# A change to a kernel

A Trainium2 kernel in Tile. Each change is traced through the code before it is run; then its result is given, and at the end why.

## The inputs

From the reference program:

~~~python
D_MODEL = 2048
BATCH = 1
SEQ = 512
DEPTH = 1
D_HGRN = D_MODEL // 2
HGRN_HEAD_DIM = 128
HGRN_HEADS = D_HGRN // HGRN_HEAD_DIM
D_CONV = D_MODEL - D_HGRN
D_MIX = D_HGRN + D_CONV
CONV_WIDTH = 3
CHUNK = 64
D_FF = -(-8 * D_MODEL // (3 * 256)) * 256
EPS = 1e-6
SPLIT_SIZES = (D_HGRN, D_HGRN, D_HGRN, D_HGRN, D_HGRN, D_CONV, D_CONV, D_CONV)
D_IN_PROJ = sum(SPLIT_SIZES)
SPLIT_OFFSETS = [int(o) for o in np.cumsum(SPLIT_SIZES)[:-1]]
kernel_name = "bidir_hgrn2_shortconv_hybrid"
_drawn_inputs = setup_inputs
def setup_inputs(seed: int = 0) -> dict:
    key = jax.random.key(seed)
    ks = jax.random.split(key, 12)
    f32 = jnp.float32
    nrm = lambda k, shape, fan_in: jax.random.normal(k, shape, f32) * (fan_in ** -0.5)
    return {
        "x": jax.random.normal(ks[0], (BATCH, SEQ, D_MODEL), f32),
        "attn_norm_w": 1.0 + 0.02 * jax.random.normal(ks[1], (DEPTH, D_MODEL), f32),
        "w_in": nrm(ks[2], (DEPTH, D_MODEL, D_IN_PROJ), D_MODEL),
        "lb_fwd": 0.1 * jax.random.normal(ks[3], (DEPTH, D_HGRN), f32),
        "lb_bwd": 0.1 * jax.random.normal(ks[4], (DEPTH, D_HGRN), f32),
        "hgrn_norm_w": 1.0 + 0.02 * jax.random.normal(ks[5], (DEPTH, D_HGRN), f32),
        "conv_w": nrm(ks[6], (DEPTH, CONV_WIDTH, D_CONV), CONV_WIDTH),
        "w_out": nrm(ks[7], (DEPTH, D_MIX, D_MODEL), D_MIX),
        "ffn_norm_w": 1.0 + 0.02 * jax.random.normal(ks[8], (DEPTH, D_MODEL), f32),
        "w_gate_up": nrm(ks[9], (DEPTH, D_MODEL, 2 * D_FF), D_MODEL),
        "w_down": nrm(ks[10], (DEPTH, D_FF, D_MODEL), D_FF),
        "final_norm_w": 1.0 + 0.02 * jax.random.normal(ks[11], (D_MODEL,), f32),
    }
def setup_inputs(seed=0):
    import zlib
    import numpy as np
    out = dict(_drawn_inputs(seed))
    spreads = {}
    factors = {'hgrn_norm_w': 7.588, 'ffn_norm_w': 4.744, 'final_norm_w': 2.903}
    for name, (base, spread) in spreads.items():
        noise = np.random.default_rng([zlib.crc32(name.encode()), seed]).standard_normal(out[name].shape)
        drawn = base * np.exp(spread * noise) if base else spread * noise
        out[name] = __import__('jax').numpy.asarray(drawn.astype(out[name].dtype))
    for name, factor in factors.items():
        out[name] = (out[name] * factor).astype(out[name].dtype)
    return out
~~~

## The kernel

This version passes the check below. Lines that stand in the diff are not repeated here, as marked.

~~~python
import math
from contextlib import ExitStack
import concourse.bass as bass
import concourse.tile as tile
from concourse import mybir
F32 = mybir.dt.float32
F32R = mybir.dt.float32r
I32 = mybir.dt.int32
AF = mybir.ActivationFunctionType
ALU = mybir.AluOpType
PSUM = bass.MemoryType.PSUM
DRAM = bass.MemoryType.DRAM
P = 128
T = 512
DM = 2048
KT = DM // P
NH = 8
NCV = 8
# ... lines 19 to 25 stand in the diff
    a = t[:]
    return bass.AP(a.tensor, a.offset + off, [list(a.ap[0])] + [list(d) for d in dims])
# ... lines 28 to 51 stand in the diff
        self.sm = c.tile([P, NSM], F32, name="sm")
# ... lines 53 to 148 stand in the diff
        ms = self.const.tile([P, 4], F32, tag="rs_ms", name=self.nm("ms"), bufs=2)
        nc.vector.tensor_scalar(out=ms[:, :g], in0=ps[:, :g], scalar1=1.0 / n, scalar2=EPS,
                                op0=ALU.mult, op1=ALU.add)
        rc = self.const.tile([P, 4], F32, tag="rs_rc", name=self.nm("rc"), bufs=2)
        nc.gpsimd.tensor_tensor(out=rc[:, :g], in0=ms[:, :g], in1=self.mhalf[:, :g], op=ALU.pow)
        diag = self.slot()
# ... lines 155 to 187 stand in the diff
                for g in range(4):
                    dims = [[2 * B, P // (2 * B)], [T + B, 2], [1, B]]
                    nc.tensor.matmul(ps[:, g * P:(g + 1) * P], kc[:, g * P:(g + 1) * P],
                                     vap(Qt, g * P, dims), start=True, stop=True)
# ... lines 192 to 198 stand in the diff
                    nc.tensor.matmul(ps[:, g * P:(g + 1) * P], Kt[:, d, g * P:(g + 1) * P],
                                     Qt[:, 1 - d, t * P:(t + 1) * P], start=True, stop=True)
                nc.scalar.copy(vap(A, P, [[1280, 2], [384, 2], [1, P]]),
# ... lines 202 to 208 stand in the diff
                        nc.tensor.matmul(ps[:, j * 256:(j + 1) * 256],
                                         Kt[:, d, s * P:(s + 1) * P],
                                         Qt[:, 1 - d, tq:tq + 256], start=True, stop=True)
                    nc.scalar.copy(A[:, 2 * d:2 * d + 2, tq:tq + 256],
                                   vap(ps, 0, [[256, 2], [1, 256]]))
# ... lines 214 to 308 stand in the diff
                                    scalar1=k.omlb[:, c:c + 1], scalar2=k.lb[:, c:c + 1],
# ... lines 310 to 426 stand in the diff
    c = np.ascontiguousarray
    cols = lambda v: np.asarray(v).reshape(-1, P).T
    x, w_in, w_out = np.asarray(x), np.asarray(w_in)[0], np.asarray(w_out)[0]
    wgu, wdn = np.asarray(w_gate_up)[0], np.asarray(w_down)[0]
    conv = np.asarray(conv_w)[0].reshape(3, 8, P).transpose(2, 1, 0).reshape(P, 24)
    small = np.concatenate([cols(attn_norm_w), cols(lb_fwd), cols(lb_bwd), cols(hgrn_norm_w), conv,
                            cols(ffn_norm_w), cols(final_norm_w)], axis=1)
    win = w_in.reshape(KT, P, 64, P)
    order = []
    for h in range(NH):
        order += [h, 8 + h, 16 + h, 32 + h]
# ... lines 438 to 444 stand in the diff
        "wi": c(wi),
        "wp": c(wp),
        "wo": c(w_out.reshape(KT, P, KT, P).transpose(2, 1, 0, 3).reshape(KT, P, DM)),
        "wg": c(wgu.reshape(KT, P, 2 * FT, P).transpose(2, 1, 0, 3).reshape(2 * FT, P, DM)),
        "wd": c(wdn.reshape(FT, P, KT, P).transpose(2, 1, 0, 3).reshape(KT, P, DFF)),
    }
def kernel(**inputs):
    import numpy as np
    import concourse.bacc as _bacc
    from concourse.bass_utils import run_bass_kernel_spmd as _run
    arrays = layout(**inputs)
    nc = _bacc.Bacc("TRN2", target_bir_lowering=False, num_devices=1)
    args = [nc.dram_tensor(n, a.shape, mybir.dt.from_np(a.dtype), kind="ExternalInput").ap()
            for n, a in arrays.items()]
    args.append(nc.dram_tensor("outT", (KT, P, T), F32, kind="ExternalOutput").ap())
    with tile.TileContext(nc) as tc:
        body(tc, *args)
    r = _run(nc, [arrays], core_ids=[0])
    got = r.results[0]["outT"]
    return np.ascontiguousarray(got.reshape(DM, T).T).reshape(1, T, DM)
~~~

## The check

Each version is built for the chip and then run in the instruction-level simulator with its race detector on. The run must end, and the outputs must be finite and agree with the reference within bounds. A version can fail by a data race, a semaphore race, a deadlock, NaN or inf, wrong values, a read of memory that it has not written, or a refusal by the build. The simulator fills memory that was never written with NaN and refuses most reads of bytes that still belong to an earlier tile. Tile gives a tile its slot at its first write; tiles of one tag take their slots in the order in which the code first writes them, while other ready work may be reordered; a deadlock over slots is found when the kernel is built. The race detector takes semaphore waits and drains, with what follows from them, as order. Queue order serves between TensorE's matmuls and transposes, except in the row-tile case below; on another engine it does not order a compute instruction's write after an earlier compute instruction's read, whatever the distance. It also counts as data races, when nothing orders them, two engines on one PSUM bank and 32-partition quadrant, reads included; two matmuls from different row tiles of one tiling mode into one bank and quadrant; and two Pool instructions in which different Q7 cores both read or both write the same 16 partitions, the cores being counted from each operand's start partition. A wait on an engine's compute instruction covers its earlier compute instructions. Most reads of SBUF or PSUM bytes last written under another tensor's name are refused, padding included.

## Change 1, to the kernel above

~~~diff
--- before.py
+++ after.py
@@ -19,7 +19,12 @@
 DFF = 5632
 FT = DFF // P
 EPS = 1e-6
-KBLOCKS = [7, 7, 7, 7, 6, 6, 4]
+KBLOCKS = [16, 16, 12]
+H = T // 2
+QW = 8 * P
+PRE = 4
+RAWB, HLB = 3, 4
+SPN, TPN, HPN = 41, 10, 18
 C_ATT, C_LBF, C_LBB, C_HN, C_CV, C_FFN, C_FIN = 0, 16, 24, 32, 40, 64, 80
 NSM = 96
 def vap(t, off, dims):
@@ -28,24 +33,21 @@
 class K:
     def __init__(self, ctx, tc):
         self.tc, self.nc, self.ctx = tc, tc.nc, ctx
-        pool = lambda *a, **k: ctx.enter_context(tc.tile_pool(*a, **k))
-        self.const = pool(name="const", bufs=1)
-        self.wp = pool(name="wp", bufs=2)
-        self.sp = pool(name="sp", bufs=60)
-        self.ps = pool(name="ps", bufs=4, space=PSUM)
-        self.dp = pool(name="dp", bufs=1, space=DRAM)
         self.n = 0
+        self.const = self.pool(ctx, "const", 1)
+        self.wp = self.pool(ctx, "wp", 3)
+        self.dp = self.pool(ctx, "dp", 1, DRAM)
+    def pool(self, ctx, name, bufs, space=None, **kw):
+        if space is not None:
+            kw["space"] = space
+        return ctx.enter_context(self.tc.tile_pool(name=name, bufs=bufs, **kw))
     def nm(self, s):
         self.n += 1
         return f"{s}_{self.n}"
-    def slot(self, dt=F32, shape=(P, T)):
-        return self.sp.tile(list(shape), dt, tag="s", name=self.nm("s"))
-    def gps(self):
-        return self.ps.tile([P, T], F32, tag="g", name=self.nm("g"), bufs=4)
-    def rps(self):
-        return self.ps.tile([P, T], F32, tag="r", name=self.nm("r"), bufs=3)
-    def mps(self):
-        return self.ps.tile([P, T], F32, tag="m", name=self.nm("m"), bufs=1)
+    def slot(self, dt=F32, pool=None):
+        return (pool or self.tp).tile([P, T], dt, tag="s", name=self.nm("s"))
+    def bank(self, tag):
+        return self.ps.tile([P, T], F32, tag=tag, name=self.nm(tag), bufs=self.banks[tag])
     def constants(self, small):
         nc = self.nc
         c = self.const
@@ -53,96 +55,103 @@
         nc.scalar.dma_start(out=self.sm, in_=small)
         self.ones = c.tile([P, P], F32, name="ones")
         nc.gpsimd.memset(self.ones, 1.0)
-        eq = []
+        self.ident = c.tile([P, P], F32, name="ident")
+        self.block_diag(self.ident, 1)
+        self.mhalf = c.tile([P, 4], F32, name="mhalf")
+        nc.vector.memset(self.mhalf, -0.5)
+    def block_diag(self, e, B):
+        nc = self.nc
+        n = P // B
+        nc.gpsimd.affine_select(e, self.ones, [[-B, n], [0, B]], ALU.is_ge, 0.0, 0, 1)
+        nc.gpsimd.affine_select(e, e, [[B, n], [0, B]], ALU.is_ge, 0.0, B - 1, -1)
+    def rec_constants(self, pool):
+        nc = self.nc
+        self.masks = []
+        prev = self.ident
         for lb in range(7):
-            B = 1 << lb
-            n = P // B
-            e = c.tile([P, P], F32, name=f"eq{B}")
-            pat = [[-B, n], [0, B]]
-            nc.gpsimd.affine_select(e, self.ones, pat, ALU.is_ge, 0.0, 0, 1)
-            pat = [[B, n], [0, B]]
-            nc.gpsimd.affine_select(e, e, pat, ALU.is_ge, 0.0, B - 1, -1)
-            eq.append(e)
-        eq.append(self.ones)
-        self.ident = eq[0]
-        self.masks = []
-        for lb in range(7):
-            m = c.tile([P, P], I32, name=f"mask{lb}")
-            nc.vector.tensor_tensor(out=m, in0=eq[lb + 1], in1=eq[lb], op=ALU.subtract)
+            if lb < 6:
+                e = pool.tile([P, P], F32, tag="eq", name=f"eq{lb}", bufs=2)
+                self.block_diag(e, 2 << lb)
+            else:
+                e = self.ones
+            m = pool.tile([P, P], I32, name=f"mask{lb}")
+            nc.vector.tensor_tensor(out=m, in0=e, in1=prev, op=ALU.subtract)
             self.masks.append(m)
-        self.mhalf = c.tile([P, 16], F32, name="mhalf")
-        nc.vector.memset(self.mhalf, -0.5)
-        d = c.tile([P, 16], F32, name="lb_d")
+            prev = e
+        d = pool.tile([P, 16], F32, name="lb_d")
         lb = self.sm[:, C_LBF:C_LBF + 16]
         nc.vector.tensor_tensor(out=d, in0=lb, in1=lb, op=ALU.subtract)
-        base = c.tile([P, 16], F32, name="lb_base")
+        base = pool.tile([P, 16], F32, name="lb_base")
         nc.vector.memset(base, math.e)
-        ex = c.tile([P, 16], F32, name="lb_e")
+        ex = pool.tile([P, 16], F32, name="lb_e")
         nc.gpsimd.tensor_tensor(out=ex, in0=base, in1=d, op=ALU.pow)
-        rs = c.tile([P, 16], F32, name="lb_r")
+        rs = pool.tile([P, 16], F32, name="lb_r")
         nc.vector.reciprocal(out=rs, in_=ex)
         nc.vector.tensor_tensor(out=ex, in0=ex, in1=rs, op=ALU.mult)
-        self.lb = c.tile([P, 16], F32, name="lb")
+        self.lb = pool.tile([P, 16], F32, name="lb")
         nc.vector.tensor_tensor(out=self.lb, in0=ex, in1=ex, op=ALU.subtract)
-        self.omlb = c.tile([P, 16], F32, name="omlb")
+        self.omlb = pool.tile([P, 16], F32, name="omlb")
         nc.vector.tensor_scalar(out=self.omlb, in0=self.lb, scalar1=-1.0, scalar2=1.0,
                                 op0=ALU.mult, op1=ALU.add)
-    def split(self, src, n, eng_hi=None):
-        nc = self.nc
-        hi = self.wp.tile([P, DM], F32R, tag="hi", name=self.nm("hi"))
-        lo = self.wp.tile([P, DM], F32R, tag="lo", name=self.nm("lo"))
-        nc.scalar.copy(hi[:, :n], src[:, :n])
-        nc.vector.tensor_tensor(out=lo[:, :n], in0=src[:, :n], in1=hi[:, :n].bitcast(F32),
-                                op=ALU.subtract)
+    def sub(self, out, a, b):
+        self.nc.vector.tensor_tensor(out=out, in0=a, in1=b, op=ALU.subtract)
+    def add(self, out, a, b):
+        self.nc.vector.tensor_tensor(out=out, in0=a, in1=b, op=ALU.add)
+    def mul(self, out, a, b):
+        self.nc.vector.tensor_tensor(out=out, in0=a, in1=b, op=ALU.mult)
+    def split(self, hi, lo, src):
+        self.nc.scalar.copy(hi, src)
+        self.sub(lo, src, hi.bitcast(F32))
+    def split_scaled(self, hi, lo, src, w):
+        self.nc.scalar.activation(hi, src, AF.Copy, scale=w)
+        self.nc.vector.scalar_tensor_tensor(out=lo, in0=src, scalar=w, in1=hi.bitcast(F32),
+                                            op0=ALU.mult, op1=ALU.subtract)
+    def hl(self, src, w=None, pool=None):
+        pool = pool or self.sp
+        hi, lo = self.slot(F32R, pool), self.slot(F32R, pool)
+        if w is None:
+            self.split(hi, lo, src)
+        else:
+            self.split_scaled(hi, lo, src, w)
         return hi, lo
-    def weights(self, dram, n=DM, pieces=1):
-        nc = self.nc
-        raw = self.wp.tile([P, DM], F32, tag="raw", name=self.nm("raw"))
-        hi = self.wp.tile([P, DM], F32R, tag="hi", name=self.nm("hi"))
-        lo = self.wp.tile([P, DM], F32R, tag="lo", name=self.nm("lo"))
+    def load(self, dram, n=DM, pieces=1):
+        raw = self.wp.tile([P, DM], F32, tag="raw", name=self.nm("raw"), bufs=RAWB)
         c = n // pieces
         for i in range(pieces):
             s = slice(i * c, (i + 1) * c)
-            nc.sync.dma_start(out=raw[:, s], in_=dram[:, s])
-            nc.scalar.copy(hi[:, s], raw[:, s])
-            nc.vector.tensor_tensor(out=lo[:, s], in0=raw[:, s], in1=hi[:, s].bitcast(F32),
-                                    op=ALU.subtract)
+            self.nc.sync.dma_start(out=raw[:, s], in_=dram[:, s])
+        return raw
+    def wsplit(self, src, n=QW, pieces=1):
+        hi = self.wp.tile([P, QW], F32R, tag="hi", name=self.nm("hi"), bufs=HLB)
+        lo = self.wp.tile([P, QW], F32R, tag="lo", name=self.nm("lo"), bufs=HLB)
+        c = n // pieces
+        for i in range(pieces):
+            s = slice(i * c, (i + 1) * c)
+            self.split(hi[:, s], lo[:, s], src[:, s])
         return hi, lo
-    def mm3(self, out, ahi, alo, bhi, blo, start, stop):
+    def weights(self, dram, n=DM, pieces=1):
+        raw = self.load(dram, n, pieces)
+        p = max(1, pieces * QW // n)
+        return [self.wsplit(raw[:, c:min(c + QW, n)], min(QW, n - c), p) for c in range(0, n, QW)]
+    def mm3(self, out, ahi, alo, bhi, blo, start, stop, **kw):
         mm = self.nc.tensor.matmul
-        mm(out, ahi, bhi, start=start, stop=False)
-        mm(out, ahi, blo, start=False, stop=False)
-        mm(out, alo, bhi, start=False, stop=stop)
-    def gemm(self, w, act, t0=0, tn=T, out=None):
-        hi, lo = w
-        ps = self.gps()
+        mm(out, ahi, bhi, start=start, stop=False, **kw)
+        mm(out, ahi, blo, start=False, stop=False, **kw)
+        mm(out, alo, bhi, start=False, stop=stop, **kw)
+    def gemm(self, ws, act, t0=0, tn=T):
+        ps = self.bank("g")
         n = len(act)
         for k in range(n):
-            s = slice(k * P, (k + 1) * P)
+            hi, lo = ws[k // 8]
+            s = slice((k % 8) * P, (k % 8 + 1) * P)
             ah, al = act[k]
             self.mm3(ps[:, :tn], hi[:, s], lo[:, s], ah[:, t0:t0 + tn], al[:, t0:t0 + tn],
                      k == 0, k == n - 1)
         return ps
-    def hl_scaled(self, src, w):
-        nc = self.nc
-        hi, lo = self.slot(F32R), self.slot(F32R)
-        nc.scalar.activation(hi, src, AF.Copy, scale=w)
-        nc.vector.scalar_tensor_tensor(out=lo, in0=src, scalar=w, in1=hi.bitcast(F32),
-                                       op0=ALU.mult, op1=ALU.subtract)
-        return hi, lo
-    def hl(self, src, pool=None):
-        nc = self.nc
-        if pool is None:
-            hi, lo = self.slot(F32R), self.slot(F32R)
-        else:
-            hi, lo = (pool.tile([P, T], F32R, tag="h", name=self.nm("h")) for _ in range(2))
-        nc.scalar.copy(hi, src)
-        nc.vector.tensor_tensor(out=lo, in0=src, in1=hi.bitcast(F32), op=ALU.subtract)
-        return hi, lo
     def rstd(self, sq, n, tn=T):
         nc = self.nc
         g = tn // P
-        ps = self.mps()
+        ps = self.bank("m")
         for i in range(g):
             nc.tensor.matmul(ps[:, i:i + 1], sq[:, i * P:(i + 1) * P], self.ones[:, 0:1],
                              start=True, stop=True)
@@ -155,33 +164,31 @@
         nc.vector.tensor_tensor(
             out=vap(diag, 0, [[P, g], [1, P]]), in0=vap(self.ident, 0, [[0, g], [1, P]]),
             in1=vap(rc, 0, [[1, g], [0, P]]), op=ALU.mult)
-        pb = self.mps()
+        pb = self.bank("m")
         nc.tensor.matmul(pb[:, :tn], self.ones, diag[:, :tn], start=True, stop=True)
         return rc, pb
-    def mul(self, out, a, b, eng=None):
-        (eng or self.nc.vector).tensor_tensor(out=out, in0=a, in1=b, op=ALU.mult)
-    def recurrence(self, h, q, Kt, T1, V):
+    def recurrence(self, q, Kt, T1, V, res):
         nc = self.nc
         rp = self.rp
         Qt = rp.tile([P, 2, T], F32, tag="Q", name=self.nm("Q"))
-        nc.vector.tensor_tensor(out=Qt[:, 0, :], in0=q, in1=T1[:, 1, :], op=ALU.mult)
-        nc.vector.tensor_tensor(out=Qt[:, 1, :], in0=q, in1=T1[:, 0, :], op=ALU.mult)
+        self.mul(Qt[:, 0, :], q, T1[:, 1, :])
+        self.mul(Qt[:, 1, :], q, T1[:, 0, :])
         A = rp.tile([P, 4, T], F32, tag="A", name=self.nm("A"))
         kd = self.slot()
-        nc.vector.tensor_tensor(out=kd, in0=Kt[:, 0, :], in1=Kt[:, 1, :], op=ALU.add)
+        self.add(kd, Kt[:, 0, :], Kt[:, 1, :])
         self.mul(kd, kd, q)
-        dc = self.mps()
+        dc = self.bank("m")
         for g in range(4):
             nc.tensor.matmul(dc[:, g:g + 1], kd[:, g * P:(g + 1) * P], self.ones[:, 0:1],
                              start=True, stop=True)
         Ad = vap(A, 0, [[T + P, 4], [1, P]])
-        nc.vector.tensor_tensor(out=Ad, in0=vap(self.ident, 0, [[0, 4], [1, P]]),
-                                in1=vap(dc, 0, [[1, 4], [0, P]]), op=ALU.mult)
+        self.mul(Ad, vap(self.ident, 0, [[0, 4], [1, P]]), vap(dc, 0, [[1, 4], [0, P]]))
+        yield
         Tl, n = T1, T
         for lb in range(9):
             B = 1 << lb
             if B < P:
-                ps = self.rps()
+                ps = self.bank("r")
                 kc = self.slot()
                 nc.scalar.copy(vap(kc, 0, [[2 * B, T // (2 * B)], [B, 2], [1, B]]),
                                vap(Kt, 0, [[2 * B, T // (2 * B)], [T + B, 2], [1, B]]))
@@ -192,7 +199,7 @@
                 nc.vector.copy_predicated(Ad, vap(self.masks[lb], 0, [[0, 4], [1, P]]),
                                           vap(ps, 0, [[P, 4], [1, P]]))
             elif B == P:
-                ps = self.rps()
+                ps = self.bank("r")
                 for g in range(4):
                     d = g % 2
                     t = g ^ 1
@@ -202,7 +209,7 @@
                                vap(ps, 0, [[256, 2], [128, 2], [1, P]]))
             else:
                 for d in range(2):
-                    ps = self.rps()
+                    ps = self.bank("r")
                     tq = 256 * (1 - d)
                     for j in range(2):
                         s = 2 * d + j
@@ -214,95 +221,155 @@
                 break
             np_ = T // (2 * B)
             kap = vap(Kt, 0, [[T + B, 2], [2 * B, np_], [1, B]])
-            nc.vector.tensor_tensor(out=kap, in0=kap, op=ALU.mult,
-                                    in1=vap(Tl, 1, [[n - 1, 2], [2, np_], [0, B]]))
+            self.mul(kap, kap, vap(Tl, 1, [[n - 1, 2], [2, np_], [0, B]]))
             qb = vap(Qt, 0, [[2 * B, np_], [1, B]])
-            nc.vector.tensor_tensor(out=qb, in0=qb, op=ALU.mult,
-                                    in1=vap(Tl, n + 1, [[2, np_], [0, B]]))
+            self.mul(qb, qb, vap(Tl, n + 1, [[2, np_], [0, B]]))
             qf = vap(Qt, T + B, [[2 * B, np_], [1, B]])
-            nc.vector.tensor_tensor(out=qf, in0=qf, op=ALU.mult,
-                                    in1=vap(Tl, 0, [[2, np_], [0, B]]))
+            self.mul(qf, qf, vap(Tl, 0, [[2, np_], [0, B]]))
             if B < P:
                 Tn = rp.tile([P, 2, n // 2], F32, tag=f"T{n // 2}", name=self.nm("T"))
-                nc.vector.tensor_tensor(out=Tn, in0=vap(Tl, 0, [[n, 2], [2, n // 2]]),
-                                        in1=vap(Tl, 1, [[n, 2], [2, n // 2]]), op=ALU.mult)
+                self.mul(Tn, vap(Tl, 0, [[n, 2], [2, n // 2]]), vap(Tl, 1, [[n, 2], [2, n // 2]]))
                 Tl, n = Tn, n // 2
-        po = self.rps()
+            yield
+        po = self.bank("r")
         for s in range(4):
             nc.tensor.matmul(po, V[s], A[:, s, :], start=(s == 0), stop=(s == 3))
-        return po
+        res.append(po)
+        yield
 def body(tc, xT, small, wi, wp, wo, wg, wd, out):
     with ExitStack() as ctx:
         k = K(ctx, tc)
-        main(k, xT, small, wi, wp, wo, wg, wd, out)
-def main(k, xT, small, wi, wp, wo, wg, wd, out):
+        k.constants(small)
+        k.sp = k.pool(ctx, "sp", SPN)
+        k.tp = k.pool(ctx, "tp", TPN)
+        k.ps = k.pool(ctx, "ps", 1, PSUM)
+        k.banks = {"g": 4, "r": 3, "m": 1}
+        x1d = k.dp.tile([KT, P, T], F32, name="x1d")
+        xnd = k.dp.tile([KT, P, H], F32, name="xnd")
+        md = k.dp.tile([KT, P, T], F32, name="md")
+        hd = k.dp.tile([FT, P, T], F32, name="hd")
+        mhl = mixer(k, ctx, xT, wi, wp, md)
+        xn, forms, pre = out_proj(k, xT, mhl, wo, x1d, xnd, wg)
+        gate_up(k, xn, forms, pre, wg, hd)
+        down(k, hd, x1d, wd, out)
+def mixer(k, ctx, xT, wi, wp, md):
     nc = k.nc
-    k.constants(small)
+    rctx = ExitStack()
+    k.rp = k.pool(rctx, "rp", 1)
+    k.rec_constants(k.rp)
     sm = k.sm
-    col = lambda c: sm[:, c:c + 1]
+    col = lambda i: sm[:, i:i + 1]
     hT = []
     ssum = k.slot()
-    wfirst = []
-    raw0 = [k.wp.tile([P, DM], F32, tag="raw", name=k.nm("raw")) for _ in range(1)]
+    raw = [k.wp.tile([P, DM], F32, tag="raw", name=k.nm("raw"), bufs=RAWB) for _ in range(2)]
+    w0 = []
     for kt in range(KT):
         xs = k.slot()
         nc.sync.dma_start(out=xs, in_=xT[kt])
-        if kt < 4:
-            nc.sync.dma_start(out=raw0[0][:, kt * T:(kt + 1) * T],
-                              in_=wi[0, 0, :, kt * T:(kt + 1) * T])
-        hT.append(k.hl_scaled(xs, col(C_ATT + kt)))
+        if kt % 2 == 0:
+            j = kt // 2
+            s = slice((j % 4) * T, (j % 4 + 1) * T)
+            nc.sync.dma_start(out=raw[j // 4][:, s], in_=wi[0, j // 4, :, s])
+        hT.append(k.hl(xs, col(C_ATT + kt)))
+        if kt % 2 == 0:
+            if kt % 4 == 0:
+                w0.append([k.wp.tile([P, QW], F32R, tag=t, name=k.nm(t), bufs=HLB) for t in ("hi", "lo")])
+            d = slice((j % 2) * T, (j % 2 + 1) * T)
+            k.split(w0[-1][0][:, d], w0[-1][1][:, d], raw[j // 4][:, s])
         if kt == 0:
             nc.gpsimd.tensor_tensor(out=ssum, in0=xs, in1=xs, op=ALU.mult)
         else:
             sq = k.slot()
             nc.scalar.activation(sq, xs, AF.Square)
             nc.gpsimd.tensor_tensor(out=ssum, in0=ssum, in1=sq, op=ALU.add)
-        if kt < 4:
-            if kt == 0:
-                w0h = k.wp.tile([P, DM], F32R, tag="hi", name=k.nm("hi"))
-                w0l = k.wp.tile([P, DM], F32R, tag="lo", name=k.nm("lo"))
-            s = slice(kt * T, (kt + 1) * T)
-            nc.scalar.copy(w0h[:, s], raw0[0][:, s])
-            nc.vector.tensor_tensor(out=w0l[:, s], in0=raw0[0][:, s], in1=w0h[:, s].bitcast(F32),
-                                    op=ALU.subtract)
-    rcol, rps = k.rstd(ssum, DM)
-    R = k.slot()
-    nc.scalar.copy(R, rps)
-    V = []
-    for g in range(2):
-        pss = [k.gps() for _ in range(4)]
-        for c in range(4):
-            w = (w0h, w0l) if (g == 0 and c == 0) else k.weights(wi[g, c])
-            for kk in range(4):
-                kt = 4 * c + kk
-                bh, bl = w[0][:, kk * T:(kk + 1) * T], w[1][:, kk * T:(kk + 1) * T]
-                for t in range(4):
-                    s = slice(t * P, (t + 1) * P)
-                    k.mm3(pss[t], hT[kt][0][:, s], hT[kt][1][:, s], bh, bl, kt == 0, kt == KT - 1)
+    RS = []
+    def values(g, w, first):
         vs = []
+        if first:
+            pss = [k.bank("g") for _ in range(4)]
+            order = [(kt, t) for kt in range(KT) for t in range(4)]
+        else:
+            two = [k.bank("g") for _ in range(2)]
+            pss = [two[t // 2] for t in range(4)]
+            order = [(kt, t) for t in range(4) for kt in range(KT)]
+        for kt, t in order:
+            hi, lo = w[kt // 4]
+            e = slice((kt % 4) * 256, (kt % 4 + 1) * 256)
+            s = slice(t * P, (t + 1) * P)
+            o = 0 if first else (t % 2) * 256
+            k.mm3(pss[t][:, o:o + 256], hT[kt][0][:, s], hT[kt][1][:, s], hi[:, e], lo[:, e],
+                  kt == 0, kt == KT - 1)
+        if first:
+            rcol, rps = k.rstd(ssum, DM)
+            R = k.slot(pool=k.sp)
+            nc.scalar.copy(R, rps)
+            rk = k.rp.tile([P, 4], F32, name="rk")
+            nc.vector.tensor_copy(out=rk, in_=rcol)
+            RS.extend([rk, R])
         for t in range(4):
-            v = k.slot()
-            nc.vector.tensor_scalar_mul(out=v, in0=pss[t], scalar1=rcol[:, t:t + 1])
+            o = 0 if first else (t % 2) * 256
+            v = k.rp.tile([P, 256], F32, tag="v", name=k.nm("v"), bufs=8)
+            nc.scalar.activation(v, pss[t][:, o:o + 256], AF.Copy, scale=RS[0][:, t:t + 1])
             vs.append(v)
-        V.append(vs)
-    mixed = []
-    def proj(i):
+        return vs
+    def proj(i, pool=None):
         ps = k.gemm(k.weights(wp[i]), hT)
-        z = k.slot()
-        k.mul(z, ps, R)
+        z = k.slot(pool=pool)
+        k.mul(z, ps, RS[1])
         return z
-    rctx = ExitStack()
-    k.rp = rctx.enter_context(k.tc.tile_pool(name="rp", bufs=1))
+    mixed = {}
+    mhl = []
+    def again(i):
+        if i in mixed:
+            m = mixed[i]
+        else:
+            m = k.slot()
+            nc.sync.dma_start(out=m, in_=md[i])
+        return k.hl(m, pool=k.hp if i < 9 else None)
+    def keep(i, m):
+        if i >= KT - 3:
+            mixed[i] = m
+        else:
+            nc.scalar.dma_start(out=md[i], in_=m)
+    def head_tail(h, po, gt):
+        o = k.slot()
+        nc.scalar.copy(o, po)
+        sq = k.slot()
+        nc.scalar.activation(sq, o, AF.Square)
+        _, pb = k.rstd(sq, P)
+        k.mul(o, o, pb)
+        m = o
+        nc.vector.scalar_tensor_tensor(out=m, in0=o, scalar=col(C_HN + h), in1=gt,
+                                       op0=ALU.mult, op1=ALU.mult)
+        keep(h, m)
+    pending = []
+    def advance(n):
+        while pending and n > 0:
+            gen = pending[0]
+            if next(gen, "end") == "end":
+                pending.pop(0)
+            n -= 1
+    def head_rest(h, q, Kt, T1, vs, gt):
+        res = []
+        yield from k.recurrence(q, Kt, T1, vs, res)
+        head_tail(h, res[0], gt)
+        yield
+    V = values(0, w0, True)
     for h in range(NH):
-        q = proj(4 * h)
+        hh = (h % 2) * P
+        vs = [v[:, hh:hh + P] for v in V]
+        q = proj(4 * h, k.sp)
         s = k.slot()
         nc.scalar.activation(s, q, AF.Sigmoid)
         k.mul(q, q, s)
+        advance(3)
         Kt = k.rp.tile([P, 2, T], F32, tag="K", name=k.nm("K"))
         T1 = k.rp.tile([P, 2, T], F32, tag="T512", name=k.nm("T1"))
         for d in range(2):
             z = proj(4 * h + 1 + d)
             c = d * 8 + h
+            if d == 0:
+                advance(100)
             nc.scalar.activation(T1[:, d, :], z, AF.Sigmoid)
             nc.scalar.activation(Kt[:, d, :], z, AF.Sigmoid, scale=-1.0)
             nc.vector.tensor_scalar(out=T1[:, d, :], in0=T1[:, d, :],
@@ -310,117 +377,225 @@
                                     op0=ALU.mult, op1=ALU.add)
             nc.vector.tensor_scalar_mul(out=Kt[:, d, :], in0=Kt[:, d, :],
                                         scalar1=k.omlb[:, c:c + 1])
-        gt = proj(4 * h + 3)
+        gt = proj(4 * h + 3, k.sp)
         s = k.slot()
         nc.scalar.activation(s, gt, AF.Sigmoid)
         k.mul(gt, gt, s)
-        hh = (h % 4) * P
-        po = k.recurrence(h, q, Kt, T1, [v[:, hh:hh + P] for v in V[h // 4]])
-        o = k.slot()
-        nc.scalar.copy(o, po)
-        sq = k.slot()
-        nc.scalar.activation(sq, o, AF.Square)
-        _, pb = k.rstd(sq, P)
-        k.mul(o, o, pb)
-        m = k.slot()
-        nc.vector.scalar_tensor_tensor(out=m, in0=o, scalar=col(C_HN + h), in1=gt,
-                                       op0=ALU.mult, op1=ALU.mult)
-        mixed.append(m)
-    for c in range(NCV):
-        b = proj(32 + 3 * c)
-        cg = proj(32 + 3 * c + 1)
-        hc = proj(32 + 3 * c + 2)
-        u = k.rp.tile([P, T + 2], F32, tag="u", name=k.nm("u"), bufs=2)
+        pending.append(head_rest(h, q, Kt, T1, vs, gt))
+        advance(3)
+        if h % 2 == 1 and h < NH - 1:
+            V = values((h + 1) // 2, [x for j in range(2) for x in k.weights(wi[(h + 1) // 2, j])], False)
+            advance(4)
+    for j in range(NCV):
+        b = proj(32 + 3 * j)
+        advance(3)
+        cg = proj(32 + 3 * j + 1)
+        advance(3)
+        hc = proj(32 + 3 * j + 2)
+        advance(3)
+        u = k.const.tile([P, T + 2], F32, tag="u", name=k.nm("u"), bufs=1)
         nc.vector.memset(u[:, 0:1], 0.0)
         nc.vector.memset(u[:, T + 1:T + 2], 0.0)
         k.mul(u[:, 1:T + 1], cg, hc)
-        w = [col(C_CV + 3 * c + j) for j in range(3)]
-        y = k.slot()
+        w = [col(C_CV + 3 * j + i) for i in range(3)]
+        y = k.slot(pool=k.sp if 8 + j >= KT - 3 else None)
         nc.vector.tensor_scalar_mul(out=y, in0=u[:, 0:T], scalar1=w[0])
-        for j in (1, 2):
-            nc.vector.scalar_tensor_tensor(out=y, in0=u[:, j:T + j], scalar=w[j], in1=y,
+        for i in (1, 2):
+            nc.vector.scalar_tensor_tensor(out=y, in0=u[:, i:T + i], scalar=w[i], in1=y,
                                            op0=ALU.mult, op1=ALU.add)
         k.mul(y, y, b)
-        mixed.append(y)
-    rctx.close()
-    hp = k.ctx.enter_context(k.tc.tile_pool(name="hp", bufs=14, reuse_waits="tile"))
-    mhl = [k.hl(m) for m in mixed]
-    x1d = k.dp.tile([KT, P, T], F32, name="x1d")
-    h2 = []
-    ssum = k.slot()
-    for e in range(KT):
-        w = k.weights(wo[e])
-        xs = k.slot()
-        nc.sync.dma_start(out=xs, in_=xT[e])
-        ps = k.gemm(w, mhl)
-        x1 = k.slot()
-        nc.vector.tensor_tensor(out=x1, in0=ps, in1=xs, op=ALU.add)
-        nc.scalar.dma_start(out=x1d[e], in_=x1)
-        h2.append(k.hl_scaled(x1, col(C_FFN + e)))
-        if e == 0:
-            nc.scalar.activation(ssum, x1, AF.Square)
-        else:
-            sq = k.slot()
-            nc.scalar.activation(sq, x1, AF.Square)
-            nc.vector.tensor_tensor(out=ssum, in0=ssum, in1=sq, op=ALU.add)
-    _, rps = k.rstd(ssum, DM)
-    R2 = k.slot()
-    nc.scalar.copy(R2, rps)
+        keep(8 + j, y)
+        if j == 1:
+            advance(100)
+            rctx.close()
+            k.hp = k.pool(ctx, "hp", HPN, reuse_waits="tile")
+        if j >= 1:
+            while len(mhl) < min(9, 2 * j):
+                mhl.append(again(len(mhl)))
+    while len(mhl) < KT:
+        mhl.append(again(len(mhl)))
+    return mhl
+def norm_rows(k, ssum):
+    _, pb = k.rstd(ssum, DM, H)
+    R = k.slot()
+    k.nc.scalar.copy(R[:, :H], pb[:, :H])
+    return R[:, :H]
+def out_proj(k, xT, mhl, wo, x1d, xnd, wg):
+    nc = k.nc
+    xn = []
+    F = {}
+    pre = {}
+    def form(name, j, src, pool=None):
+        f = k.slot(F32R, pool or k.sp)
+        k.split(f[:, :H], f[:, H:], src)
+        F[name, j] = (f[:, :H], f[:, H:])
+    def scale(h, R):
+        for kt in [j + 8 * i for j in range(8) for i in range(2)]:
+            x = xn[h][kt]
+            nc.vector.scalar_tensor_tensor(out=x, in0=x, scalar=k.sm[:, C_FFN + kt:C_FFN + kt + 1],
+                                           in1=R, op0=ALU.mult, op1=ALU.mult)
+            yield kt, x
+    for h in range(2):
+        ts = slice(h * H, (h + 1) * H)
+        pairs = [k.slot(pool=k.sp) for _ in range(8)]
+        xn.append([pairs[kt % 8][:, (kt // 8) * H:(kt // 8 + 1) * H] for kt in range(KT)])
+        ssum = k.slot()[:, :H]
+        for e in range(KT):
+            ws = k.weights(wo[e])
+            xs = k.slot()[:, :H]
+            nc.sync.dma_start(out=xs, in_=xT[e, :, ts])
+            ps = k.gemm(ws, mhl, h * H, H)
+            x1 = xn[h][e]
+            k.add(x1, ps[:, :H], xs)
+            nc.scalar.dma_start(out=x1d[e, :, ts], in_=x1)
+            if e == 0:
+                nc.scalar.activation(ssum, x1, AF.Square)
+            else:
+                sq = k.slot()[:, :H]
+                nc.scalar.activation(sq, x1, AF.Square)
+                k.add(ssum, ssum, sq)
+        if h == 0:
+            for kt, x in scale(0, norm_rows(k, ssum)):
+                nc.scalar.dma_start(out=xnd[kt], in_=x)
+                form(("b11", "b21")[kt // 8], kt % 8, x)
+    for f in range(2):
+        pre[f] = first_products(k, F, wg, f)
+    R = norm_rows(k, ssum)
+    for kt, x in scale(1, R):
+        if kt >= 8:
+            j = kt - 8
+            n = 0
+            tmp = k.slot()
+            t1, t2 = tmp[:, :H], tmp[:, H:]
+            old = k.slot()
+            b12, b22, b11, b21 = xn[1][j], xn[1][kt], old[:, :H], old[:, H:]
+            nc.sync.dma_start(out=b11, in_=xnd[j])
+            nc.sync.dma_start(out=b21, in_=xnd[kt])
+            pl = k.hp if j < 3 else None
+            p3 = k.hp if j < 4 else None
+            k.sub(t1, b12, b11)
+            form("t1", j, t1, p3)
+            k.sub(t2, b22, t1)
+            form("t2", j, t2, p3)
+            form("b22", j, b22, p3)
+            k.sub(b12, b22, b12)
+            form("t3", j, b12, pl)
+            k.sub(b21, b21, t2)
+            form("t4", j, b21, pl)
+            if j % 2 == 1 and len(pre) < PRE:
+                pre[len(pre)] = first_products(k, F, wg, len(pre))
+    return xn, F, pre
+def product(k, ps, w, F, name, start, stop):
+    for j in range(8):
+        s = slice(j * P, (j + 1) * P)
+        bh, bl = F[name, j]
+        k.mm3(ps[:, :H], w[0][:, s], w[1][:, s], bh, bl, start and j == 0, stop and j == 7,
+              skip_group_check=True)
+def first_products(k, F, wg, f):
+    raw = k.load(wg[f])
+    w11 = k.wsplit(raw[:, :QW])
+    w12 = k.wsplit(raw[:, QW:])
+    a = k.bank("r")
+    product(k, a, w11, F, "b11", True, False)
+    keep = k.slot()
+    k.nc.scalar.copy(keep[:, :H], a[:, :H])
+    product(k, a, w12, F, "b21", False, True)
+    k.nc.scalar.copy(keep[:, H:], a[:, :H])
+    return keep
+def gate_up(k, xn, F, pre, wg, hd):
+    nc = k.nc
+    for f in range(FT):
+        r1 = k.load(wg[f])
+        r2 = k.load(wg[FT + f])
+        a11, a12, a21, a22 = r1[:, :QW], r1[:, QW:], r2[:, :QW], r2[:, QW:]
+        b, d = k.bank("g"), k.bank("g")
+        S = k.wp.tile([P, QW], F32, tag="S", name=k.nm("S"), bufs=2)
+        cc = k.slot()
+        c1, c5 = cc[:, :H], cc[:, H:]
+        if f in pre:
+            c1, g1 = pre[f][:, :H], pre[f][:, H:]
+        else:
+            a = k.bank("r")
+            w = k.wsplit(a11)
+            product(k, a, w, F, "b11", True, False)
+            nc.scalar.copy(c1, a[:, :H])
+        k.add(S, a21, a22)
+        w = k.wsplit(S)
+        product(k, d, w, F, "t1", True, False)
+        nc.scalar.copy(c5, d[:, :H])
+        if f not in pre:
+            w = k.wsplit(a12)
+            product(k, a, w, F, "b21", False, True)
+            g1 = a[:, :H]
+        k.sub(S, S, a11)
+        w = k.wsplit(S)
+        product(k, b, w, F, "t2", True, False)
+        e = k.slot()
+        k.add(e[:, :H], c1, b[:, :H])
+        k.sub(a21, a11, a21)
+        w = k.wsplit(a21)
+        product(k, b, w, F, "t3", False, False)
+        k.add(e[:, H:], c1, b[:, :H])
+        k.sub(S, a12, S)
+        w = k.wsplit(S)
+        product(k, d, w, F, "b22", False, True)
+        w = k.wsplit(a22)
+        product(k, b, w, F, "t4", False, True)
+        s = k.slot()
+        u = k.slot()
+        nc.scalar.activation(s[:, :H], g1, AF.Sigmoid)
+        k.mul(s[:, :H], s[:, :H], g1)
+        g2 = e[:, :H]
+        k.add(g2, g2, d[:, :H])
+        nc.scalar.activation(s[:, H:], g2, AF.Sigmoid)
+        k.mul(s[:, H:], s[:, H:], g2)
+        k.add(u[:, H:], e[:, H:], c5)
+        k.add(u[:, :H], c1, b[:, :H])
+        k.mul(u, u, s)
+        nc.scalar.dma_start(out=hd[f], in_=u)
+def down(k, hd, x1d, wd, out):
+    nc = k.nc
     acc = []
+    f0 = 0
+    for nb in KBLOCKS:
+        hid = []
+        for i in range(nb):
+            t = k.slot()
+            nc.sync.dma_start(out=t, in_=hd[f0 + i])
+            hid.append(k.hl(t, pool=k.hp if i < 9 else None))
+        w = [wd[d, :, f0 * P:(f0 + nb) * P] for d in range(KT)]
+        if f0 + nb == FT:
+            for h in range(2):
+                last(k, w, nb, hid, acc, out, h)
+        else:
+            for d in range(KT):
+                if f0 == 0:
+                    t = k.slot(pool=k.sp)
+                    nc.sync.dma_start(out=t, in_=x1d[d])
+                    acc.append(t)
+                ps = k.gemm(k.weights(w[d], nb * P), hid)
+                k.add(acc[d], acc[d], ps)
+        f0 += nb
+def last(k, w, nb, hid, acc, out, h):
+    nc = k.nc
+    ts = slice(h * H, (h + 1) * H)
+    ssum = k.slot()[:, :H]
     for d in range(KT):
-        a = k.slot()
-        nc.sync.dma_start(out=a, in_=x1d[d])
-        acc.append(a)
-    f0 = 0
-    for nb in KBLOCKS[:]:
-        last = f0 + nb == FT
-        hid = []
-        for f in range(f0, f0 + nb):
-            g = k.gemm(k.weights(wg[f]), h2)
-            u = k.gemm(k.weights(wg[FT + f]), h2)
-            gs = k.slot()
-            k.mul(gs, g, R2)
-            sg = k.slot()
-            nc.scalar.activation(sg, gs, AF.Sigmoid)
-            k.mul(gs, gs, sg)
-            us = k.slot()
-            k.mul(us, u, R2)
-            k.mul(us, us, gs)
-            hid.append(k.hl(us, hp))
-        dw = wd[:, :, f0 * P:(f0 + nb) * P]
-        if not last:
-            for d in range(KT):
-                ps = k.gemm(k.weights(dw[d], nb * P), hid)
-                nc.vector.tensor_tensor(out=acc[d], in0=acc[d], in1=ps, op=ALU.add)
-        else:
-            final(k, dw, nb, hid, acc, out)
-        f0 += nb
-def final(k, dw, nb, hid, acc, out):
-    nc = k.nc
-    HN = T // 2
-    for hf in range(2):
-        t0 = hf * HN
-        ts = slice(t0, t0 + HN)
-        ssum = k.slot()
-        for d in range(KT):
-            ps = k.gemm(k.weights(dw[d], nb * P), hid, t0, HN)
-            nc.vector.tensor_tensor(out=acc[d][:, ts], in0=acc[d][:, ts], in1=ps[:, :HN], op=ALU.add)
-            if d == 0:
-                nc.scalar.activation(ssum[:, :HN], acc[d][:, ts], AF.Square)
-            else:
-                sq = k.slot()
-                nc.scalar.activation(sq[:, :HN], acc[d][:, ts], AF.Square)
-                nc.vector.tensor_tensor(out=ssum[:, :HN], in0=ssum[:, :HN], in1=sq[:, :HN], op=ALU.add)
-        _, pb = k.rstd(ssum, DM, HN)
-        R = k.slot()
-        nc.scalar.copy(R[:, :HN], pb[:, :HN])
-        for d in range(KT):
-            o = k.slot()
-            nc.vector.scalar_tensor_tensor(out=o[:, :HN], in0=acc[d][:, ts],
-                                           scalar=k.sm[:, C_FIN + d:C_FIN + d + 1],
-                                           in1=R[:, :HN], op0=ALU.mult, op1=ALU.mult)
-            eng = nc.sync if d % 2 else nc.scalar
-            eng.dma_start(out=out[d, :, ts], in_=o[:, :HN])
+        ps = k.gemm(k.weights(w[d], nb * P), hid, h * H, H)
+        a = acc[d][:, ts]
+        k.add(a, a, ps[:, :H])
+        if d == 0:
+            nc.scalar.activation(ssum, a, AF.Square)
+        else:
+            sq = k.slot()[:, :H]
+            nc.scalar.activation(sq, a, AF.Square)
+            k.add(ssum, ssum, sq)
+        nc.scalar.activation(a, a, AF.Copy, scale=k.sm[:, C_FIN + d:C_FIN + d + 1])
+    _, pb = k.rstd(ssum, DM, H)
+    for d in range(KT):
+        a = acc[d][:, ts]
+        k.mul(a, a, pb[:, :H])
+        (nc.sync if d % 2 else nc.scalar).dma_start(out=out[d, :, ts], in_=a)
 def layout(x, attn_norm_w, w_in, lb_fwd, lb_bwd, hgrn_norm_w, conv_w, w_out, ffn_norm_w,
            w_gate_up, w_down, final_norm_w):
     import numpy as np
@@ -438,7 +613,7 @@
     for j in range(NCV):
         order += [40 + j, 48 + j, 56 + j]
     wp = win[:, :, order, :].transpose(2, 1, 0, 3).reshape(56, P, DM)
-    wi = w_in[:, 3072:4096].reshape(4, 4, P, 2, T).transpose(3, 0, 2, 1, 4).reshape(2, 4, P, DM)
+    wi = w_in[:, 3072:4096].reshape(2, 8, P, 4, 256).transpose(3, 0, 2, 1, 4).reshape(4, 2, P, DM)
     return {
         "xT": c(x[0].T).reshape(KT, P, T),
         "small": c(small),
~~~

### Trace

1. Diff in order.
- Constants: `KBLOCKS = [16, 16, 12]`, `H`=256, `QW`=1024, pool counts 41, 10, 18.
- `K.__init__`: pools built through `pool()`, `slot` defaults to `tp`, and `bank(tag)` serves PSUM.
- Constants: identity and ones stay in `const`; masks, `eq` (bufs 2) and lb tiles move to `rp`; `mhalf` is [P,4].
- `load`/`wsplit`/`weights`: raw is 2048 wide, hi/lo are 1024 wide.
- `gemm` indexes `ws[k // 8]`; `recurrence` becomes a generator.
- `mixer`: values in 4 groups of 256 columns, heads advanced in steps, conv `u` in `const`, mixed rows through DRAM `md`.
- `out_proj`, `first_products`, `gate_up`: two token halves and a seven-product block scheme.
- `down`/`last`: hidden rows through DRAM `hd`.
- `layout`: `wi` becomes (4,2,P,DM).

2. Space, in bytes per partition. wp: raw 3×8192=24576, hi 4×4096=16384, lo 16384, S 2×4096=8192, sum 65536. sp 41×2048=83968, tp 20480. const: 384+512+512+16+32+32+2056=3544. Sum 173528. rp: Q 4096, A 8192, K 4096, T512 4096, T256 to T4 4064, masks 3584, eq 1024, six lb tiles 384, rk 16, v 8×1024=8192, sum 37744. Total 211272; 208 KiB is 212992. Rounding every small tile up to 128 bytes adds about 1.3 KiB, giving about 212608. `hp` is 18×2048=36864, below the closed `rp`. It fits, narrowly. The Trainium skill gives about 208 KiB usable. PSUM: 4+3+1=8 banks.

3. Masks. lb=0: `eq0` (B=2) minus ident; lb=1: B=4 minus `eq0`; lb=2 takes slot 0, whose last reader was lb=1. lb=6: ones minus B=64. The same differences as before.

4. `wi` layout: row index is a·1024+b·128+p, column g·256+c, so `wi[g, j]` holds at b·256+c the row block 8j+b. `w[kt // 4]` with offset `(kt % 4) * 256` matches. First load: kt=0 gives j=0, raw[0] 0:512; kt=2 gives 512:1024, both into w0[0]; kt=14 gives j=7, raw[1] 1536:2048 into w0[3]. Four hi and four lo tiles equal `HLB`.

5. Does a second `start=True` in one bank damage values? For g≥1 the order is t-major: t=0 finishes all 16 kt in columns 0:256, then t=1 starts in 256:512. The Trainium skill's PSUM page says the first matmul's flag clears bits, not data, across the bank. The t=0 group is already closed, so its data stand. In the first call four groups interleave, but each has its own bank.

6. Generators against single-buffered `rp`. Steps per head: 1, then 8 yields (lb 0..7), 1 for `po`, 1 for the tail. `Kt`/`T1` of head h+1 are named before `advance(100)` but first written by `nc.scalar.activation(T1[:, d, :]...` after it, so head h has been emitted in full by then. V: 8 slots, generations of 4; the third generation is written at h=3, and head 1 was drained at h=2. Head 7: three steps at the end, nine in conv j=0, and `advance(100)` at j=1 precedes `rctx.close()`. After that no line reads `rp`: R is in `sp`, `u` in `const`.

7. `sp` slots, 41. Mixer: hT 32, R 1, q/gt overlap 3, at most 36; last conv: 33+3 y=36. The seven late `again` pairs (14) follow every `proj`, so hT slots are free to release. out_proj: 14+8+16=38 in half 0; half 1 asks 8 more while 3 are free, and the other 5 come from half-0 pairs whose accessors all come earlier. Scaling half 1: mhl gone, 16+8 pairs; hp takes 12 (t1, t2, b22 for j<4) plus 6 (t3, t4 for j<3) = 18 exactly. sp takes 2 at j=3 and 5 at each of j=4..7, 22 in all, while pairs leave one per j; end 38. down: 14+16=30, and the next block's 14 need old hid slots, freed by earlier gemms. No cycle.

8. `tp` slots, 10. Conv: b, cg, hc, y plus o, sq, diag and one m. out_proj: 4 keeps, R, tmp, old = 7. gate_up: 4 pre plus cc, e, s, u = 8. raw has 3: r1, r2, next r1; next r2 waits only on earlier work.

9. Algebra. t1=B12−B11, t2=B22−t1, t3=B22−B12, t4=B21−t2 (sign flipped). `b12` is overwritten only after `t1` has read it. Weights: S1=a21+a22, S2=S1−a11, S3=a11−a21, S4=a12−S2. Bank d: S1·t1, copied to c5, then S4·B22. Bank b: S2·t2; e left = P1+that; then S3·t3; e right; then a22·t4. Gate half 1 = e left + d, up half 0 = c1 + b, up half 1 = e right + c5: these are the block products. Bank a: P1, copied, then a12·B21 gives gate half 0. Correct, with f<4 taking both from `keep`.

10. Do mid-group reads lose accumulation? `nc.scalar.copy(c5, d[:, :H])` reads d before more matmuls with start False. The Trainium skill allows a synchronised read of a partial sum. Bits stay set since nothing else starts in that bank: b and d are separate tiles, hence separate banks. Tile's same-bank dependencies put PE after the reader. `skip_group_check=True` goes with these calls.

11. In-place writes. `scale` overwrites x1 after its DMA to `x1d`, `a21` is rewritten after `k.add(S, a21, a22)` has read it, and `S` is rewritten after its `wsplit` reads: these are tracked tile accesses with WAR waits. `last` squares `a` before scaling it.

12. DRAM and unwritten bytes. `md[0..12]` are written by `keep` before `again` reads them: i=0,1 at j=1, i=8 after conv 0. 13..15 stay in `sp` and md's rows for them are unread. `xnd`, `x1d`, `hd` are each written whole before their reads. `cc` left half is unwritten for f<4, but c1 is rebound to `pre`. Partial tiles `R[:, :H]`, `ssum` and `sq` are read only at `:H`. A last-block weight row of 1536 splits into 1024 and 512, and k=8..11 read 0:512 of the second. Closed.

13. Operands: PSUM is read by ScalarE and VectorE only, one PSUM input per Vector instruction; Pool stays on SBUF; the matmul width of 256 lies inside one bank. Precision: hi/lo splits keep three products, and block sums enlarge rounding by a small factor; norm-weight factors scale values but not relative error.

14. Forecast: no fault found. The riskiest new accesses are the mid-group reads of b and d, closed by separate banks and start False, and the space total, about 1.7 KB under the limit. What remains is tolerance and padding. A pass is expected.

Verdict before the run: it passes the check (chance of passing: 83 in 100).

### Result

The version passed the check.

## Why change 1 passed

A near version deadlocked:

~~~text
DeadlockException: Deadlock detected!
Tile s_2448_19144 (needed by I-19145, InstDMACopy from kernel.py::574) is waiting for a slot of tag 's' of pool 'tp' (bufs=10); all of that tag's slots are held by s_2378_18524, s_2385_18586, s_2392_18648, s_2399_18710, s_2406_18772, s_2413_18834, s_2420_18896, s_2427_18958, s_2434_19020, s_2441_19082.
Tile g_2482_19404 (needed by I-19405, InstMatmult from kernel.py::138) is waiting for a slot of tag 'g' of pool 'ps' (bufs=4); all of that tag's slots are held by g_2454_19156, g_2461_19218, g_2468_19280, g_2475_19342.
[cut]
~~~

From that version to this one:

~~~diff
--- before.py
+++ after.py
@@ -571,5 +571,5 @@
             for d in range(KT):
                 if f0 == 0:
-                    t = k.slot()
+                    t = k.slot(pool=k.sp)
                     nc.sync.dma_start(out=t, in_=x1d[d])
                     acc.append(t)
~~~

The easiest break is in `down`: 16 `acc` tiles live from the first block to the last while loads, squares and row sums keep asking for slots. Tag `s` of pool `tp` has `TPN` = 10 slots. The line `t = k.slot(pool=k.sp)` puts the accumulators in `sp`, which has 41. By then the `mhl`, `xn` and form tiles have had their last readers in code. A block of 16 rows takes 9 pairs from `hp` (18 tiles) and 7 pairs from `sp` (14 tiles); with 16 accumulators that is 30 of 41.

The near version had `t = k.slot()`, which means `tp`. The message names an `s` tile of `tp`, needed by an `InstDMACopy`, with all ten slots held. The ten holders' names step evenly by seven, which fits one accumulator per pass of the `d` loop; that they are the first ten accumulators is likely, not printed. None can be released, because later blocks and `last` still read `acc[d]`, so the eleventh waits for ever. The four held `g` banks likely follow: `k.add(acc[d], acc[d], ps)` cannot drain the bank of the eleventh product. The rule comes from the message and the pool sizes in the code.

On a chip. No chip run of this version is shown, and a pass in the simulator leaves that open.

The trace in hindsight. The forecast was right; step 7 decided it, with "down: 14+16=30" in `sp`. Step 8 left `down` out of its `tp` count: there only the row load, `ssum`, a square or the `diag` of `rstd` is asked for, since `acc` is in `sp`.

Step 7 is right at "sp takes 2 at j=3": t1, t2 and b22 use `p3`, which is `hp` for j<4, so only t3 and t4 use `sp`; that is 2, so the number stands, and 2+4×5=22 also stands. Its "end 38" stands too: its "16+8" is the 16 b11/b21 forms and the 8 pair tiles of half 1, and with 22 forms more and the 8 pair tiles released that is 38 of 41. The b11/b21 forms take 16 `sp` slots in half 0, sharing with the eight `pairs` of half 1 and mhl's 14.

Step 14's "about 1.7 KB under the limit" leaves out the rounding that step 2 adds; with it about 0.4 KB is left. The pass settles the space doubt.

To carry over. When a change moves tiles between pools, count for each pool and tag the tiles that stay live across a whole loop, and compare with `bufs`. Sixteen accumulators read by later blocks cannot live in a ten-slot tag.
